# A change to a kernel

A Trainium2 kernel in raw Bass. Each change is traced through the code before it is run; then its result is given, and at the end why.

## The inputs

From the reference program:

~~~python
D_MODEL = 1024
BATCH = 1
SEQ = 1024
DEPTH = 1
CTX_LEN = 256
GRID_W = 64
POOL_WIDTH = D_MODEL
POOL_GROUPS = 4
POOL_GROUP_DIM = POOL_WIDTH // POOL_GROUPS
POOL_WINDOWS = (2, 4, 8, 16)
N_HEADS = 16
QK_NOPE = 128
QK_ROPE = 64
V_DIM = 128
Q_LORA = 256
KV_LORA = 128
MLA_WIDTH = N_HEADS * V_DIM
ROPE_THETA = 10000.0
Q_BLOCK = 128
NORM_EPS = 1e-6
IN_SPLITS = (POOL_WIDTH, POOL_WIDTH, Q_LORA, KV_LORA + QK_ROPE, MLA_WIDTH, D_MODEL, D_MODEL)
IN_WIDTH = sum(IN_SPLITS)
kernel_name = "hybrid_pool_mla_prefix_dit_block"
_drawn_inputs = setup_inputs
def setup_inputs(seed: int = 0) -> dict:
    key = jax.random.key(seed)
    ks = jax.random.split(key, 20)
    f32 = jnp.float32
    n = lambda k, shape, s: jax.random.normal(k, shape, f32) * s
    return {
        "x": n(ks[0], (BATCH, SEQ, D_MODEL), 1.0),
        "c": n(ks[1], (BATCH, D_MODEL), 1.0),
        "ctx": n(ks[2], (BATCH, CTX_LEN, D_MODEL), 1.0),
        "c_ctx": n(ks[3], (D_MODEL,), 1.0),
        "ada_w": n(ks[4], (DEPTH, D_MODEL, 3 * D_MODEL), D_MODEL ** -0.5),
        "ada_b": n(ks[5], (DEPTH, 3 * D_MODEL), 0.02),
        "norm_g": 1.0 + n(ks[6], (DEPTH, D_MODEL), 0.05),
        "w_in": n(ks[7], (DEPTH, D_MODEL, IN_WIDTH), D_MODEL ** -0.5),
        "b_gate": n(ks[8], (DEPTH, 2 * D_MODEL), 0.02),
        "w_pool": n(ks[9], (DEPTH, POOL_GROUPS, POOL_GROUP_DIM, POOL_GROUP_DIM), POOL_GROUP_DIM ** -0.5),
        "pool_scale": 1.0 + n(ks[10], (DEPTH, POOL_WIDTH), 0.1),
        "q_norm_g": 1.0 + n(ks[11], (DEPTH, Q_LORA), 0.05),
        "w_qb": n(ks[12], (DEPTH, Q_LORA, N_HEADS * (QK_NOPE + QK_ROPE)), Q_LORA ** -0.5),
        "kv_norm_g": 1.0 + n(ks[13], (DEPTH, KV_LORA), 0.05),
        "w_kvb": n(ks[14], (DEPTH, KV_LORA, N_HEADS * (QK_NOPE + V_DIM)), KV_LORA ** -0.5),
        "w_proj_pool": n(ks[15], (DEPTH, POOL_WIDTH, D_MODEL), POOL_WIDTH ** -0.5),
        "w_proj_mla": n(ks[16], (DEPTH, MLA_WIDTH, D_MODEL), MLA_WIDTH ** -0.5),
        "w_out": n(ks[17], (DEPTH, D_MODEL, D_MODEL), D_MODEL ** -0.5),
        "final_g": 1.0 + n(ks[18], (D_MODEL,), 0.05),
    }
def setup_inputs(seed=0):
    import zlib
    import numpy as np
    out = dict(_drawn_inputs(seed))
    spreads = {}
    factors = {'ctx': 8.0,
     'ada_b': 4.093,
     'norm_g': 2.679,
     'b_gate': 8.0,
     'q_norm_g': 8.0,
     'kv_norm_g': 8.0}
    for name, (base, spread) in spreads.items():
        noise = np.random.default_rng([zlib.crc32(name.encode()), seed]).standard_normal(out[name].shape)
        drawn = base * np.exp(spread * noise) if base else spread * noise
        out[name] = __import__('jax').numpy.asarray(drawn.astype(out[name].dtype))
    for name, factor in factors.items():
        out[name] = (out[name] * factor).astype(out[name].dtype)
    return out
~~~

## The kernel

This version passes the check below. Parts that the changes do not touch are left out, as marked.

~~~python
from contextlib import ExitStack
import concourse.bass as bass
from concourse import mybir
F32 = mybir.dt.float32
F32R = mybir.dt.float32r
BF16 = mybir.dt.bfloat16
ACT = mybir.ActivationFunctionType
ALU = mybir.AluOpType
AX_X = mybir.AxisListType.X
P = 128
D = 1024
KT = D // P
SEQ = 1024
CTX = 256
XT = SEQ // P
CT = CTX // P
KEYS = SEQ + CTX
NKT = KEYS // P
HALF = 512
NHALF = SEQ // HALF
QT = HALF // P
HEADS = 16
PAIRS = HEADS // 2
NOPE = 128
ROPE = 64
RH = ROPE // 2
VD = 128
QL = 256
QLT = QL // P
KVL = 128
LORA = QL + KVL + ROPE
MLA = HEADS * VD
WINDOWS = (2, 4, 8, 16)
GROUPS = len(WINDOWS)
PAD = max(WINDOWS) // 2
UW = SEQ + 2 * PAD
EPS = 1e-6
SCALE = float(NOPE + ROPE) ** -0.5
O_U = 0
O_GP = O_U + D
O_QA = O_GP + D
O_KV = O_QA + QL
O_GM = O_KV + KVL + ROPE
O_MP = O_GM + MLA
O_MM = O_MP + D
R_ADAB, R_NG, R_BG, R_PS, R_QG, R_C, R_CC, R_END = 0, 24, 32, 48, 56, 58, 66, 74
class Chip:
    pass
def mm3(nc, out, ah, al, bh, bl, first, last):
    nc.tensor.matmul(out, ah, bh, start=first, stop=False)
    nc.tensor.matmul(out, ah, bl, start=False, stop=False)
    return nc.tensor.matmul(out, al, bh, start=False, stop=last)
def loaded_as(nc, ctx, raw_name, name, shape):
# ... lines 54 to 59 stand in the diff
    nc.gpsimd.wait_ge(k.wH_rdy, n + 1)
    nc.gpsimd.tensor_tensor(k.wL[:, slot, :], k.wst[:, slot, :], k.wH[:, slot, :].bitcast(F32),
                            ALU.subtract).then_inc(k.wL_rdy, 1)
def stage_tokens(nc, k):
    GT = [(0, QT), (QT, QT), (XT, CT)]
    NG = len(GT)
    XB = 3
    XS = 6
    AS = 4
    assert XT + CT - XS == GT[0][1]
    with ExitStack() as ctx:
        def sb(name, shape, dt=F32):
            return ctx.enter_context(nc.sbuf_tensor(name, shape, dt))
        def sem(name):
            return ctx.enter_context(nc.semaphore(name))
        with ExitStack() as place:
            k.wH, k.wL = (place.enter_context(nc.sbuf_tensor(n, [P, 2, D], F32R)) for n in ("wH", "wL"))
        xs = sb("xs", [P, XS, D])
        vecs = sb("vecs", [R_END, P])
        junk = sb("junk", [P, D], BF16)
        wlH = sb("wlH", [P, KT, LORA], F32R)
        wl_raw, wlL = loaded_as(nc, ctx, "wl_raw", "wlL", [P, KT, LORA])
        vec4, hcH = loaded_as(nc, ctx, "vec4", "hcH", [P, KT, CTX])
        hcL = sb("hcL", [P, KT, CTX], F32R)
        htmp = sb("htmp", [P, 2, HALF])
        kcos = sb("kcos", [P, XT, RH])
        ksin = sb("ksin", [P, XT, RH])
        kvg = sb("kvg", [P, KVL])
        condT = sb("condT", [P, 2 * KT])
        cond = k.cond
        cond4 = sb("cond4", [P, KT, 4], F32R)
        modp = sb("modp", [P, 2 * KT, 2])
        mod = sb("mod", [P, 2 * KT, 2])
        gain = sb("gain", [P, KT, 2])
        ssq = sb("ssq", [P, XT + CT])
        rst = sb("rst", [P, XT + CT])
        rstd = sb("rstd", [P, XT + CT])
        lms = sb("lms", [P, XT + CT, 2])
        lsd = sb("lsd", [P, XT + CT, 2])
        lrs = sb("lrs", [P, XT + CT, 2])
        qn = sb("qn", [P, 2, QL])
        cn = sb("cn", [P, 2, KVL])
        rp1 = sb("rp1", [P, 2, ROPE])
        rp2 = sb("rp2", [P, 2, ROPE])
        kr = sb("kr", [P, 2, ROPE])
        krH = sb("krH", [P, 2, 2, ROPE], F32R)
# ... lines 106 to 113 stand in the diff
        ps_v = pb("ps_v")
        ps_x.append(ps_v)
        ps_row = [ps_p[0], ps_p[1], ps_t, ps_u]
        vec_in = sem("vec_in")
        tab_in = sem("tab_in")
        ada_in = [sem(f"ada_in{j}") for j in range(AS)]
        x_in = [sem(f"x_in{j}") for j in range(XS)]
        wl_in = sem("wl_in")
        vt_ps = sem("vt_ps")
        vt_rdy = sem("vt_rdy")
        th_rdy = sem("th_rdy")
        cond_rdy = sem("cond_rdy")
        ada_used = sem("ada_used")
        cond4H_rdy = sem("cond4H_rdy")
        cond4_rdy = sem("cond4_rdy")
        adaH_rdy = sem("adaH_rdy")
        adaL_rdy = sem("adaL_rdy")
        row_act = sem("row_act")
        row_dve = sem("row_dve")
        ada_ps = sem("ada_ps")
        modp_rdy = sem("modp_rdy")
        mod_rdy = sem("mod_rdy")
        gain_rdy = sem("gain_rdy")
        ssq_rdy = sem("ssq_rdy")
        rst_rdy = sem("rst_rdy")
        rstd_rdy = sem("rstd_rdy")
        xn_rdy = sem("xn_rdy")
        x_ps = sem("x_ps")
        hH_rdy = sem("hH_rdy")
        ht_rdy = sem("ht_rdy")
        hL_rdy = sem("hL_rdy")
        wlH_rdy = sem("wlH_rdy")
        wlL_rdy = sem("wlL_rdy")
        p_ps = sem("p_ps")
        lms_rdy = sem("lms_rdy")
        lsd_rdy = sem("lsd_rdy")
        lrs_rdy = sem("lrs_rdy")
        rope_step = sem("rope_step")
        lat_rdy = sem("lat_rdy")
        latH_rdy = sem("latH_rdy")
        latL_rdy = sem("latL_rdy")
        t_ps = sem("t_ps")
        tH_rdy = sem("tH_rdy")
        tL_rdy = sem("tL_rdy")
        block = ctx.enter_context(nc.Block())
        def x_tile(t):
            return k.x[t * P:(t + 1) * P, :] if t < XT else k.ctx[(t - XT) * P:(t - XT + 1) * P, :]
        def hslice(g, ft):
            t0, n = GT[g]
            if t0 < XT:
                return k.hH[:, ft, t0 * P:(t0 + n) * P], k.hL[:, ft, t0 * P:(t0 + n) * P], n * P
            return hcH[:, ft, :], hcL[:, ft, :], n * P
        def ada_slot(t, kt):
            s = kt % AS
            return t[:, 2 * s:2 * s + 2, :].rearrange("p a b -> p (a b)")
        @block.sync
        def _(sp):
# ... lines 171 to 204 left out
        def _(act):
            def ada_hi(kt):
                act.wait_ge(ada_in[kt % AS], 16 * (kt // AS + 1))
                nc.scalar.activation(ada_slot(k.hH, kt), ada_slot(k.h_raw, kt), ACT.Copy).then_inc(adaH_rdy, 1)
# ... lines 209 to 224 left out
            def modulate(g):
# ... lines 226 to 228 left out
                for ft in range(KT):
                    act.wait_ge(x_ps, KT * g + ft + 1)
                    hi, _, n = hslice(g, ft)
                    j = int(g == NG - 1)
                    nc.scalar.activation(hi, ps_x[(KT * g + ft) % XB][:, 0:n], ACT.Identity, scale=gain[:, ft, j:j + 1],
# ... lines 234 to 236 left out
            def latent_stats(t):
                act.wait_ge(p_ps, t + 1)
                ps = ps_p[t % 2]
# ... lines 240 to 261 left out
            def latent_T_hi(t):
                act.wait_ge(t_ps, t + 1)
                c = slice(t * P, (t + 1) * P)
# ... lines 265 to 303 left out
        def _(dve):
            nc.vector.memset(k.eps[:], EPS)
            dve.wait_ge(vt_ps, 1)
            nc.vector.tensor_copy(k.vt[:, 0:R_END], ps_v[:, 0:R_END]).then_inc(vt_rdy, 1)
# ... lines 308 to 325 left out
            def modulate(g):
                for ft in range(KT):
# ... lines 328 to 333 left out
                    j = int(g == NG - 1)
                    nc.vector.tensor_scalar(htmp[:, ft % 2, 0:n], ps_x[i % XB][:, 0:n], gain[:, ft, j:j + 1],
                                            mod[:, ft, j:j + 1], ALU.mult, ALU.add).then_inc(ht_rdy, 1)
# ... lines 337 to 340 left out
            def latents(t):
                s = t % 2
                a = 0 if t < XT else 1
                ps = ps_p[s]
# ... lines 345 to 379 left out
            def latents_T_lo(t):
                c = slice(t * P, (t + 1) * P)
# ... lines 382 to 390 left out
            for kt in range(KT):
# ... lines 392 to 394 left out
                nc.vector.tensor_tensor(ada_slot(k.hL, kt), ada_slot(k.h_raw, kt), ada_slot(k.hH, kt).bitcast(F32),
# ... lines 396 to 429 left out
        def _(pool):
            def modulated_lo(g):
                for ft in range(KT):
                    i = KT * g + ft
                    pool.wait_ge(ht_rdy, i + 1)
# ... lines 435 to 437 left out
            for g in range(NG):
                modulated_lo(g)
            pool.wait_ge(x_ps, NG * KT)
# ... lines 441 to 443 left out
        def _(pe):
            pe.wait_ge(vec_in, 16 * 8)
            nc.tensor.transpose(ps_v[:, 0:R_END], vecs[:], k.ident[0:R_END, 0:R_END]).then_inc(vt_ps, 1)
            pe.wait_ge(cond4_rdy, 1)
            for kt in range(KT):
                pe.wait_ge(adaL_rdy, kt + 1)
                for c in range(4):
                    cc = slice(c * HALF, (c + 1) * HALF)
                    nc.tensor.matmul(ps_row[c][0:4, :], cond4[:, kt, :], ada_slot(k.hH, kt)[:, cc], start=(kt == 0),
                                     stop=False)
                    last = nc.tensor.matmul(ps_row[c][0:4, :], cond4[:, kt, :], ada_slot(k.hL, kt)[:, cc],
                                            start=False, stop=(kt == KT - 1))
                last.then_inc(ada_used, 1)
            def transposes(g, ft):
                t0, n = GT[g]
                if ft == 0:
                    pe.wait_ge(xn_rdy, t0 + n)
                i = KT * g + ft
                if i >= XB:
                    pe.wait_ge(ht_rdy, i - XB + 1)
                for t in range(t0, t0 + n):
                    last = nc.tensor.transpose(ps_x[i % XB][:, (t - t0) * P:(t - t0 + 1) * P],
                                               xs[:, t % XS, ft * P:(ft + 1) * P], k.ident[:])
                last.then_inc(x_ps, 1)
            def project(t, g=None):
                w = LORA if t < XT else LORA - QL
                hi, lo = (k.hH, k.hL) if t < XT else (hcH, hcL)
                c = slice(t * P, (t + 1) * P) if t < XT else slice((t - XT) * P, (t - XT + 1) * P)
                if t >= 2:
                    pe.wait_ge(lat_rdy, t - 1)
                for kt in range(KT):
                    if t == 0:
                        pe.wait_ge(wlL_rdy, kt + 1)
                        pe.wait_ge(hL_rdy, kt + 1)
                    last = mm3(nc, ps_p[t % 2][:, 0:w], hi[:, kt, c], lo[:, kt, c], wlH[:, kt, LORA - w:],
                               wlL[:, kt, LORA - w:], kt == 0, kt == KT - 1)
                    if kt == KT - 1:
                        last.then_inc(p_ps, 1)
                    if g is not None:
                        transposes(g, kt)
            def turn(t):
                s = t % 2
                pe.wait_ge(latL_rdy, t + 1)
                if t:
                    pe.wait_ge(tL_rdy, t)
                if t < XT:
                    for i in range(QLT):
                        nc.tensor.transpose(ps_t[:, i * P:(i + 1) * P], qn[:, s, i * P:(i + 1) * P], k.ident[:])
                nc.tensor.transpose(ps_t[:, 2 * P:3 * P], cn[:, s, :], k.ident[:])
                nc.tensor.transpose(ps_t[:, 3 * P:4 * P], krH[:, s, :, :].rearrange("p a b -> p (a b)").bitcast(F32),
                                    k.ident[:])
                nc.tensor.transpose(ps_u[:, 0:P], krL[:, s, :, :].rearrange("p a b -> p (a b)").bitcast(F32),
                                    k.ident[:]).then_inc(t_ps, 1)
            for ft in range(XB):
                transposes(0, ft)
            pe.wait_ge(row_act, 1)
            pe.wait_ge(row_dve, 1)
            for o in range(2 * KT):
                last = nc.tensor.transpose(ps_ada[:, 4 * o:4 * o + 4],
                                           vec4[0:4, :, :].rearrange("p a b -> p (a b)")[:, o * P:(o + 1) * P],
                                           k.ident[0:4, 0:4])
            last.then_inc(ada_ps, 1)
            for ft in range(XB, KT):
                transposes(0, ft)
            for t in range(XT + CT):
                if t == QT:
                    pe.wait_ge(hL_rdy, 2 * KT)
                if t == XT:
                    pe.wait_ge(hL_rdy, 3 * KT)
# ... lines 513 to 518 stand in the diff
                      k.w_qb[:, bass.ds(h * (NOPE + ROPE), NOPE + ROPE)].rearrange("(a p) n -> p a n", p=P)
                      ).then_inc(k.wq_in[slot], 16)
    nc.sync.dma_start(k.wkv_st[:, slot, :], k.w_kvb[:, bass.ds(h * (NOPE + VD), NOPE + VD)]
                      ).then_inc(k.wq_in[slot], 16)
def load_rope(nc, k, half):
    c = slice(half * HALF, (half + 1) * HALF)
    nc.sync.dma_start(k.cs[:, 0, :], k.qcos_d[:, c]).then_inc(k.cs_in, 16)
    nc.sync.dma_start(k.cs[:, 1, :], k.qsin_d[:, c]).then_inc(k.cs_in, 16)
def stage_gates(nc, k):
    G_PER = HEADS // GROUPS
    G0 = KT
    GP0 = G0 + GROUPS * (G_PER + 1)
    MM0, MP0, PA0 = GP0 + KT, GP0 + 2 * KT, GP0 + 3 * KT
    UNITS = PA0 + KT
    GM = 2 * KT
    G_USES = 2 * G_PER + 4
    GPM = GM + GROUPS * G_USES
    MMM = GPM + 2 * KT
    GPH = KT + GROUPS * (G_PER + 3)
    assert UNITS % 2 == 0 and GM % 4 == 0 and G_USES % 4 == 0
    with ExitStack() as ctx:
        def sb(name, shape, dt=F32):
            return ctx.enter_context(nc.sbuf_tensor(name, shape, dt))
        def sem(name):
            return ctx.enter_context(nc.semaphore(name))
        wst, w_in = k.wst, k.w_in_sem
        wH, wL = k.wH, k.wL
        for name in ("wH", "wL"):
            sb(name + "_place", [P, 2, D])
        with ExitStack() as place:
            for name, shape in (("wq_st", [P, 2, QLT, NOPE + ROPE]), ("wkv_st", [P, 2, NOPE + VD]), ("cs", [P, 2, HALF])):
                k.__dict__[name] = place.enter_context(nc.sbuf_tensor(name, shape, F32))
        pA = sb("pA", [P, UW])
        pB = sb("pB", [P, UW])
        inv = sb("inv", [P, SEQ])
        up = sb("up", [P, KT, UW])
        dH = sb("dH", [P, 2, SEQ], F32R)
        dL = sb("dL", [P, 2, SEQ], F32R)
# ... lines 557 to 567 stand in the diff
        ones_rdy = sem("ones_rdy")
        gate_in = [sem("gate_in0"), sem("gate_in1")]
        gate_sum = sem("gate_sum")
        gate_ps = sem("gate_ps")
        gate_rdy = sem("gate_rdy")
        th_rdy = sem("th_rdy2")
        stored = k.stored
        inv_in = sem("inv_in")
        win = sem("win")
        d_rdy = sem("d_rdy")
        dH_rdy = sem("dH_rdy")
        dL_rdy = sem("dL_rdy")
        zp_rdy = sem("zp_rdy")
        zpH_rdy = sem("zpH_rdy")
        zpL_rdy = sem("zpL_rdy")
        thp_in = [sem("thp_in0"), sem("thp_in1")]
        block = ctx.enter_context(nc.Block())
        def w_cols(c0):
            return k.w_in[:, bass.ds(c0, P)].rearrange("(a p) n -> p a n", p=P)
        @block.sync
        def _(sp):
            def load(slot, src):
                sp.dma_start(wst[:, slot, :].rearrange("p (a n) -> p a n", a=KT), src).then_inc(w_in[slot], 16)
            with sp.Fori(1, KT // 2) as i:
                for b in range(2):
                    sp.wait_ge(wL_rdy, 2 * i + (b - 1))
                    load(b, w_cols((2 * i + b) * P + O_U))
            for g in range(GROUPS):
                if g:
                    sp.wait_ge(d_rdy, 2 * g)
                sp.dma_start(inv[:], k.pool_inv[g:g + 1, :].to_broadcast([P, SEQ])).then_inc(inv_in, 16)
                n = G0 + (G_PER + 1) * g
                with sp.Fori(0, G_PER // 2) as i:
                    for b in range(2):
                        sp.wait_ge(wL_rdy, 2 * i + (n + b - 1))
                        load((n + b) % 2, w_cols((2 * i + (G_PER * g + b)) * P + O_GM))
                n += G_PER
                sp.wait_ge(wL_rdy, n - 1)
                sp.dma_start(wst[:, n % 2, 0:2 * 2 * P].rearrange("p (a n) -> p a n", a=2),
                             k.w_pool[g].rearrange("(a p) n -> p a n", p=P)).then_inc(w_in[n % 2], 16)
            def pair(i, n0, off):
                for b in range(2):
                    sp.wait_ge(wL_rdy, 2 * i + (n0 + b - 1))
                    load(b, w_cols((2 * i + b) * P + off))
            for n0, off in ((GP0, O_GP), (MM0, O_MM)):
                with sp.Fori(0, KT // 2) as i:
                    pair(i, n0, off)
            sp.wait_ge(dL_rdy, KT)
            for kt in range(2):
                sp.dma_start((pA, pB)[kt][:, 0:D], k.ada_w[kt * P:(kt + 1) * P, 2 * D:3 * D]).then_inc(gate_in[kt], 16)
            with sp.Fori(0, KT // 2 - 1) as i:
                pair(i, MP0, O_MP)
# ... lines 620 to 631 left out
            for b in range(2):
                sp.wait_ge(wL_rdy, PA0 + b - 1)
# ... lines 634 to 636 left out
            with sp.Fori(0, KT // 2 - 1) as i:
                for b in range(2):
                    pool_tanh(i, b)
                    sp.wait_ge(wL_rdy, 2 * i + (PA0 + b + 1))
# ... lines 641 to 648 left out
        def _(pool):
            nc.gpsimd.memset(up[:, :, 0:PAD], 0.0)
            nc.gpsimd.memset(up[:, :, PAD + SEQ:UW], 0.0).then_inc(pads, 1)
            for n in range(2, UNITS):
                pool.wait_ge(used, n - 1)
                split_weights(nc, k, n % 2, n)
        @block.scalar
        def _(act):
            for g in range(GROUPS):
                for q in range(G_PER):
                    for h in range(2):
                        m = GM + G_USES * g + 2 * q + h
                        act.wait_ge((half_ps, used)[h], (KT + (G_PER + 3) * g, G0 + (G_PER + 1) * g)[h] + q + 1)
                        if g or q:
                            act.wait_ge(ev_dve, m - 1 if q else m - 5)
                        nc.scalar.activation(th[:, h, :], bank[m % 4][:], ACT.Tanh, scale=0.5).then_inc(th_rdy, 1)
# ... lines 665 to 667 left out
                    if q in (1, 2):
                        j = 2 * g + q - 1
                        act.wait_ge(d_rdy, j + 1)
                        if g:
                            act.wait_ge(used, G0 + (G_PER + 1) * g)
                        nc.scalar.activation(dH[:, q - 1, :], (pA if g % 2 else pB)[:, 0:SEQ], ACT.Copy
                                             ).then_inc(dH_rdy, 1)
            with act.Fori(0, KT // 2) as i:
                for b in range(2):
                    for h in range(2):
                        act.wait_ge((half_ps, used)[h], 2 * i + ((GPH, GP0)[h] + b + 1))
                        act.wait_ge(ev_dve, 4 * i + (GPM + 2 * b + h - 1))
                        nc.scalar.activation(th[:, h, :], bank[2 * b + h][:], ACT.Tanh, scale=0.5).then_inc(th_rdy, 1)
            act.wait_ge(zp_rdy, 2 * KT)
            for seg, (dst, bg) in enumerate(((k.th_d, KT), (k.thp_d, 0))):
                for j in range(KT):
                    for h in range(2):
                        r = seg * 2 * KT + 2 * j + h
                        act.wait_ge((half_ps, used)[h], (GPH, GP0)[h] + (seg + 1) * KT + j + 1)
                        act.wait_ge(stored[h], 16 * (HEADS + seg * KT + j))
                        nc.scalar.activation(ob[:, h, :], bank[r % 4][:], ACT.Tanh, scale=0.5,
# ... lines 689 to 691 left out
            act.wait_ge(used, PA0)
            for kt in range(KT):
                nc.scalar.activation(k.hH[:, kt, :], up[:, kt, PAD:PAD + SEQ], ACT.Copy).then_inc(zpH_rdy, 1)
# ... lines 695 to 701 left out
        def _(dve):
            nc.vector.memset(ones[:], 1.0).then_inc(ones_rdy, 1)
            dve.wait_ge(pads, 1)
            with dve.Fori(0, KT // 2) as i:
                for b in range(2):
                    for h in range(2):
                        dve.wait_ge((half_ps, used)[h], 2 * i + (b + 1))
                        nc.vector.tensor_copy(up[:, bass.ds(2 * i + b, 1), PAD + h * HALF:PAD + (h + 1) * HALF],
                                              bank[2 * b + h][:].unsqueeze(1)).then_inc(ev_dve, 1)
# ... lines 711 to 736 left out
            for g in range(GROUPS):
                for q in range(G_PER):
                    for h in range(2):
# ... lines 740 to 744 left out
                        nc.vector.scalar_tensor_tensor(out=ob[:, h, :], in0=th[:, h, :], scalar=1.0,
                                                       in1=bank[m % 4][:], op0=ALU.add, op1=ALU.mult
# ... lines 747 to 756 left out
                        pool_tile(g, 2 * g + q)
                for dt in range(2):
                    for h in range(2):
                        m = GM + G_USES * g + 2 * G_PER + 2 * dt + h
                        dve.wait_ge(*((used, G0 + (G_PER + 1) * (g + 1)) if dt and h else
                                      (half_ps, KT + (G_PER + 3) * g + G_PER + 2 * dt + h + 1)))
                        nc.vector.tensor_scalar(up[:, 2 * g + dt, PAD + h * HALF:PAD + (h + 1) * HALF], bank[m % 4][:],
                                                k.vt[:, R_PS + 2 * g + dt:R_PS + 2 * g + dt + 1], None,
                                                ALU.mult).then_inc(ev_dve, 1)
            for h in range(2):
                dve.wait_ge(stored[h], 16 * HEADS)
            with dve.Fori(0, KT // 2) as i:
                for b in range(2):
                    for h in range(2):
                        a = 2 * b + h
                        dve.wait_ge(th_rdy, 4 * i + (2 * HEADS + a + 1))
                        nc.vector.scalar_tensor_tensor(out=ob[:, h, :], in0=th[:, h, :], scalar=1.0,
                                                       in1=bank[a][:], op0=ALU.add, op1=ALU.mult).then_inc(ev_dve, 1)
                        dve.wait_ge(ev_dve, 4 * i + (GPM + a + 1))
                        t = up[:, bass.ds(2 * i + b, 1), PAD + h * HALF:PAD + (h + 1) * HALF]
                        nc.vector.scalar_tensor_tensor(out=t, in0=t, scalar=0.5, in1=ob[:, h, :].unsqueeze(1),
                                                       op0=ALU.mult, op1=ALU.mult).then_inc(zp_rdy, 1)
            for kt in range(KT):
                dve.wait_ge(gate_in[kt % 2], 16 * (kt // 2 + 1))
                row, c = (pA, pB)[kt % 2][:, 0:D], k.cond[:, kt, 0:1]
                if kt:
                    dve.wait_ge(gate_sum, kt)
                    nc.vector.scalar_tensor_tensor(out=inv[:], in0=row, scalar=c, in1=inv[:], op0=ALU.mult,
                                                   op1=ALU.add).then_inc(gate_sum, 1)
                else:
                    nc.vector.tensor_scalar(inv[:], row, c, None, ALU.mult).then_inc(gate_sum, 1)
            for kt in range(KT):
                dve.wait_ge(zpH_rdy, kt + 1)
                nc.vector.tensor_tensor(k.hL[:, kt, :], up[:, kt, PAD:PAD + SEQ], k.hH[:, kt, :].bitcast(F32),
                                        ALU.subtract).then_inc(zpL_rdy, 1)
            dve.wait_ge(gate_ps, 1)
            nc.vector.scalar_tensor_tensor(out=k.gateT[:], in0=ps_gate[:],
                                           scalar=0.5, in1=k.vt[:, R_ADAB + 2 * KT:R_ADAB + 3 * KT],
                                           op0=ALU.mult, op1=ALU.add).then_inc(gate_rdy, 1)
            with dve.Fori(0, KT // 2) as i:
                for b in range(2):
                    for h in range(2):
                        a = 2 * b + h
                        dve.wait_ge((half_ps, used)[h], 2 * i + ((GPH, GP0)[h] + 3 * KT + b + 1))
                        dve.wait_ge(thp_in[h], 32 * i + 16 * (b + 1))
                        dve.wait_ge(stored[h], 32 * i + 16 * (HEADS + 2 * KT + b))
                        nc.vector.scalar_tensor_tensor(out=ob[:, h, :], in0=th[:, h, :], scalar=1.0,
                                                       in1=bank[a][:], op0=ALU.add, op1=ALU.mult).then_inc(ev_dve, 1)
        @block.tensor
        def _(pe):
            def unit(slot, n, b0, free=None, free_at=0):
                pe.wait_ge(wL_rdy, n + 1)
# ... lines 809 to 826 stand in the diff
                with pe.Fori(0, G_PER // 2) as i:
                    for b in range(2):
                        unit((n + b) % 2, 2 * i + (n + b), 2 * b, ev_dve, 4 * i + (m + 2 * b - 3))
                n, m = n + G_PER, m + 2 * G_PER
                pe.wait_ge(wL_rdy, n + 1)
                pe.wait_ge(dL_rdy, 2 * g + 2)
                for dt in range(2):
                    for h in range(2):
                        pe.wait_ge(ev_dve, m + 2 * dt + h - 3)
                        for kt in range(2):
                            w = slice(kt * 2 * P + dt * P, kt * 2 * P + (dt + 1) * P)
                            c = slice(h * HALF, (h + 1) * HALF)
                            last = mm3(nc, bank[2 * dt + h][:], wH[:, n % 2, w], wL[:, n % 2, w], dH[:, kt, c],
                                       dL[:, kt, c], kt == 0, kt == 1)
                        last.then_inc(used if dt and h else half_ps, 1)
            units(GP0, ev_dve, GPM - 3)
            pe.wait_ge(ev_dve, MMM)
            for b in range(2):
                unit(b, MM0 + b, 2 * b)
            units(MM0, ev_act, -3, first=1)
            units(MP0, ev_act, 2 * KT - 3)
            pe.wait_ge(ev_act, 4 * KT)
            pe.wait_ge(ones_rdy, 1)
            pe.wait_ge(gate_sum, KT)
            for o in range(KT):
                last = nc.tensor.matmul(ps_gate[:, o:o + 1], inv[:, o * P:(o + 1) * P], ones[:], start=True, stop=True)
            last.then_inc(gate_ps, 1)
            pe.wait_ge(wL_rdy, PA0 + 1)
            for kt in range(KT):
                pe.wait_ge(zpL_rdy, kt + 1)
                for h in range(2):
                    w, c = slice(kt * P, (kt + 1) * P), slice(h * HALF, (h + 1) * HALF)
                    last = mm3(nc, bank[h][:], wH[:, 0, w], wL[:, 0, w], k.hH[:, kt, c], k.hL[:, kt, c],
                               kt == 0, kt == KT - 1)
                    if kt == KT - 1:
                        last.then_inc((half_ps, used)[h], 1)
            unit(1, PA0 + 1, 2)
            units(PA0, ev_dve, MMM - 3, first=1)
QCHUNKS = ((0, 512), (512, 1024), (1024, KEYS))
QKT = (((0, 1, 2), (3, 4), (5, 6), (7, 8, 9)),
       ((0, 1, 2), (3, 4, 5), (6, 7), (8, 9)),
       ((0, 1, 2), (3, 4, 5), (6, 7), (8, 9)),
       ((0, 1), (2, 3), (4, 5, 6), (7, 8, 9)))
M_PRO = 4
TAIL = ("R", "o", "y0", "y1", "y2", "y3", "y4", "R last", "y5", "o last", "y6", "y7",
        "h0", "h1", "h2", "h3", "h4", "h5", "h6", "h7")
def unit_products(j, kind):
    y = kind != "first"
    last = kind == "last"
    prev = ["R", "o"] * (y or j > 1)
    if j == 0:
        return [["rope"], prev, ["turn", "q"], ["absorb"]]
# ... lines 879 to 904 left out
def stage_attention(nc, k):
# ... lines 906 to 908 left out
    with ExitStack() as ctx:
        def sb(name, shape, dt=F32):
            return ctx.enter_context(nc.sbuf_tensor(name, shape, dt))
        def sem(name):
            return ctx.enter_context(nc.semaphore(name))
        with ExitStack() as place:
            k.wo_raw, k.woL = loaded_as(nc, place, "wo_raw", "woL", [P, KT, D])
            k.woH = place.enter_context(nc.sbuf_tensor("woH", [P, KT, D], F32R))
# ... lines 917 to 946 left out
        ps_s = ctx.enter_context(nc.psum_tensor("ps_s", [P, 3 * 512], F32))
        ps_pt = [ctx.enter_context(nc.psum_tensor(f"ps_pt{b}", [P, HALF], F32)) for b in range(2)]
        ps_o = ctx.enter_context(nc.psum_tensor("ps_o", [P, HALF], F32))
        ps_m = [ctx.enter_context(nc.psum_tensor(f"ps_m{b}", [P, HALF], F32)) for b in range(2)]
# ... lines 951 to 984 left out
        block = ctx.enter_context(nc.Block())
# ... lines 986 to 1011 left out
        def _(sp):
# ... lines 1013 to 1053 left out
            for b in range(2):
                f = slice(b * KT // 2, (b + 1) * KT // 2)
# ... lines 1056 to 1125 left out
        def _(act):
# ... lines 1127 to 1152 left out
            def rope_hi(r, half):
                act.wait_ge(tq_rdy, r + 1)
                c = slice(half * HALF, (half + 1) * HALF)
# ... lines 1156 to 1252 left out
        def _(dve):
            def lo(out, x, hi):
                return nc.vector.tensor_tensor(out, x, hi.bitcast(F32), ALU.subtract)
            def small(name, at, b, half=0, slot=0, hi=None, unit=None):
# ... lines 1257 to 1265 left out
                elif name == "R":
                    dve.wait_ge(m_ps, at + 1)
                    dve.wait_ge(sg_in, 16 * (unit + 1))
# ... lines 1269 to 1283 left out
            def rope_lo(r, half):
                dve.wait_ge(q2H_rdy, r + 1)
                c = slice(half * HALF, (half + 1) * HALF)
# ... lines 1287 to 1291 left out
            def maximum(u, j, qt, c):
                n = 4 * u + qt
                dve.wait_ge(s_chunk[c], n + 1)
                last = nc.vector.tensor_reduce(mx[:, j % 2, qt, c:c + 1], ps_s[:, slice(*QCHUNKS[c])], AX_X, ALU.max)
# ... lines 1296 to 1311 left out
            def body(i, kind):
                for j in range(4):
# ... lines 1314 to 1317 left out
                    def filler(name):
# ... lines 1319 to 1324 left out
                        small(name, at, b, half=(j + 1) % 2, slot=(j // 2 + 1) % 2, hi=hi, unit=w)
# ... lines 1326 to 1358 left out
            def tail(n):
                name = TAIL[n].split()[0]
                small(name, TAIL0 + n, (TAIL0 + n) % 2, unit=v if "last" in TAIL[n] else v - 1)
                if name[0] in "yh":
                    if name in ("y0", f"y{KT // 2}"):
                        dve.wait_ge(th_in_sem[int(name != "y0")], 16)
                    c = slice((name[0] == "h") * HALF, ((name[0] == "h") + 1) * HALF)
# ... lines 1366 to 1382 left out
        def _(pe):
            def small(name, at, b, half=0, slot=0, unit=None, ju=None):
# ... lines 1385 to 1391 left out
                elif name == "absorb":
                    for kt in range(QLT):
                        w = slice(kt * P, (kt + 1) * P)
                        last = mm3(nc, ps[:, w], opH[:, w], opL[:, w], opH[:, 2 * P:3 * P], opL[:, 2 * P:3 * P],
                                   True, True)
                elif name == "q":
                    for kt in range(QLT):
                        w = slice(kt * P, (kt + 1) * P)
                        c = slice(half * HALF, (half + 1) * HALF)
                        last = mm3(nc, ps[:], wcH[:, slot, w], wcL[:, slot, w], k.qnH[:, kt, c], k.qnL[:, kt, c],
                                   kt == 0, kt == QLT - 1)
                elif name == "rope":
                    for kt in range(QLT):
                        c = slice(half * HALF, (half + 1) * HALF)
                        last = mm3(nc, ps[:], wrH[:, kt, :, :].rearrange("p a b -> p (a b)"),
                                   wrL[:, kt, :, :].rearrange("p a b -> p (a b)"), k.qnH[:, kt, c], k.qnL[:, kt, c],
                                   kt == 0, kt == QLT - 1)
                elif name == "R":
                    pe.wait_ge(rinv_rdy, unit + 1)
# ... lines 1411 to 1413 left out
                elif name == "o":
                    pe.wait_ge(opL_rdy, unit + 1)
                    last = mm3(nc, ps[:], wvH[:, slot, :], wvL[:, slot, :], opH[:], opL[:], True, True)
                else:
                    y_half = int(name[0] == "h")
                    w = slice(int(name[1]) * P, (int(name[1]) + 1) * P)
                    for hp in range(2):
                        last = mm3(nc, ps[:], wpH[:, hp, w], wpL[:, hp, w], zH[:, hp, y_half, :], zL[:, hp, y_half, :],
                                   hp == 0, hp == 1)
                last.then_inc(m_ps, 1)
            def scores(j, qt, c):
                half, hp = j % 2, j // 2
                lo_, hi_ = QCHUNKS[c]
                t = slice(qt * P, (qt + 1) * P)
                t2 = slice(half * HALF + qt * P, half * HALF + (qt + 1) * P)
                kc = slice(lo_, hi_)
# ... lines 1430 to 1443 left out
            def values(v, kt):
# ... lines 1445 to 1447 left out
                mm3(nc, ps_o[:], k.ctokH[:, kt, :], k.ctokL[:, kt, :], ptH[:, kt % 2, :], ptL[:, kt % 2, :],
# ... lines 1449 to 1457 left out
            def body(i, kind):
                for j in range(4):
# ... lines 1460 to 1465 left out
                    def filler(name):
# ... lines 1467 to 1481 left out
                        elif name == "o":
                            pe.wait_ge(wvL_rdy, 2 * i + j // 2)
                            small(name, a, b, slot=(j // 2 + 1) % 2, unit=w)
                        elif name == "R":
                            small(name, a, b, unit=w, ju=j)
# ... lines 1487 to 1527 left out
            def tail(n):
                last = "last" in TAIL[n]
                small(TAIL[n].split()[0], TAIL0 + n, (TAIL0 + n) % 2, slot=1, unit=v if last else v - 1,
# ... lines 1531 to 1548 left out
def stage_output(nc, k):
    with ExitStack() as ctx:
        def sb(name, shape, dt=F32):
            return ctx.enter_context(nc.sbuf_tensor(name, shape, dt))
        def sem(name):
            return ctx.enter_context(nc.semaphore(name))
# ... lines 1555 to 1563 left out
        yp_in, yL = loaded_as(nc, ctx, "yp_in", "yL", [P, KT, SEQ])
        xr.append(sb("xr1", [P, D]))
        res = sb("res", [P, 2, D])
        fsq = sb("fsq", [P, XT, 3])
        ps_r = [ctx.enter_context(nc.psum_tensor(f"ps_r{b}", [P, HALF], F32)) for b in range(8)]
        ps_g = ps_r[6:8]
# ... lines 1570 to 1587 left out
        block = ctx.enter_context(nc.Block())
# ... lines 1589 to 1633 left out
        def _(dve):
# ... lines 1635 to 1641 left out
            for h in range(2):
                dve.wait_ge(gt_ps, h + 1)
                nc.vector.tensor_scalar(gate[:, h * HALF:(h + 1) * HALF], ps_g[h][:], 0.5, None, ALU.mult
                                        ).then_inc(gt_rdy, 1)
            dve.wait_ge(gt_rdy, 2)
            for t in range(XT):
                if t >= 2:
                    dve.wait_ge(out_done[t % 2], 16 * (t // 2))
                for h in range(2):
                    dve.wait_ge(r_ps, 2 * t + h + 1)
                    c = slice(h * HALF, (h + 1) * HALF)
# ... lines 1653 to 1667 left out
        def _(pe):
            for h in range(2):
                for f in range(QT):
                    ft = h * QT + f
                    last = nc.tensor.transpose(ps_g[h][:, f * P:(f + 1) * P],
                                               k.gateT[:, ft:ft + 1].to_broadcast([P, P]), k.ident[:])
                last.then_inc(gt_ps, 1)
            def product(n, kt):
                ts, c = slice(n // 2 * P, (n // 2 + 1) * P), slice(n % 2 * HALF, (n % 2 + 1) * HALF)
                return mm3(nc, ps_r[n % 8][:], yH[:, kt, ts], yL[:, kt, ts], woH[:, kt, c], woL[:, kt, c],
                           kt == 0, kt == KT - 1)
            for kt in range(KT):
                pe.wait_ge(yL_rdy, kt + 1)
                pe.wait_ge(woL_rdy, kt + 1)
                for n in range(6):
                    last = product(n, kt)
                    if kt == KT - 1:
                        last.then_inc(r_ps, 1)
            for n in range(6, 2 * XT):
                if n == 6:
                    pe.wait_ge(gt_rdy, 2)
                if n >= 8:
                    pe.wait_ge(r_read, n - 7)
                for kt in range(KT):
                    last = product(n, kt)
                last.then_inc(r_ps, 1)
def build_program(nc, k):
    with ExitStack() as ctx:
        def sb(name, shape, dt=F32):
            return ctx.enter_context(nc.sbuf_tensor(name, shape, dt))
        k.ident = sb("ident", [P, P])
        k.vt = sb("vt", [P, R_END])
        k.eps = sb("eps", [P, 1])
        k.qgs = sb("qgs", [P, QLT])
        k.bgh = sb("bgh", [P, 2 * KT])
        k.gateT = sb("gateT", [P, KT])
        k.cond = sb("cond", [P, KT, 2])
        k.woH_rdy, k.woL_rdy, k.yH_rdy = (ctx.enter_context(nc.semaphore(n)) for n in ("woH_rdy", "woL_rdy", "yH_rdy"))
        k.stored = [ctx.enter_context(nc.semaphore(f"stored{h}")) for h in range(2)]
        k.wq_in = [ctx.enter_context(nc.semaphore(f"wq_in{b}")) for b in range(2)]
        k.cs_in = ctx.enter_context(nc.semaphore("cs_in"))
        k.wo_in_sem = ctx.enter_context(nc.semaphore("wo_in_sem"))
        with ExitStack() as place:
            k.th_in, k.yH = loaded_as(nc, place, "th_in", "yH", [P, KT, SEQ])
        with ExitStack() as latents:
            def lat(name, shape, dt=F32R):
                return latents.enter_context(nc.sbuf_tensor(name, shape, dt))
            k.qnH = lat("qnH", [P, QLT, SEQ])
            k.qnL = lat("qnL", [P, QLT, SEQ])
            k.cH = lat("cH", [P, KEYS])
            k.cL = lat("cL", [P, KEYS])
            k.k2H = lat("k2H", [P, KEYS])
            k.k2L = lat("k2L", [P, KEYS])
            k.ctokH = lat("ctokH", [P, NKT, KVL])
            k.ctokL = lat("ctokL", [P, NKT, KVL])
            with ExitStack() as early:
                k.hH = early.enter_context(nc.sbuf_tensor("hH", [P, KT, SEQ], F32R))
                k.h_raw, k.hL = loaded_as(nc, early, "h_raw", "hL", [P, KT, SEQ])
# ... lines 1726 to 1731 stand in the diff
            stage_attention(nc, k)
        stage_output(nc, k)
def rope_tables():
    import numpy as np
    half = ROPE // 2
    inv = (1.0 / (np.float32(10000.0) ** (np.arange(0, half, 2, dtype=np.float32) / np.float32(half)))).astype(np.float32)
    t = np.arange(SEQ)
    ang = np.concatenate([(t // 64).astype(np.float32)[:, None] * inv, (t % 64).astype(np.float32)[:, None] * inv], axis=1)
    cos, sin = np.cos(ang).astype(np.float32), np.sin(ang).astype(np.float32)
    q_cos = np.tile(cos.T, (P // RH, 1))
    q_sin = np.concatenate([-sin.T, sin.T] * (P // ROPE), axis=0)
    return cos, sin, np.ascontiguousarray(q_cos), np.ascontiguousarray(q_sin)
def pool_counts():
    import numpy as np
    t = np.arange(SEQ)
    rows = [1.0 / (np.clip(t + w // 2, 0, SEQ) - np.clip(t - w // 2, 0, SEQ)).astype(np.float32) for w in WINDOWS]
    return np.stack(rows).astype(np.float32)
def kernel(x, c, ctx, c_ctx, ada_w, ada_b, norm_g, w_in, b_gate, w_pool, pool_scale, q_norm_g, w_qb,
           kv_norm_g, w_kvb, w_proj_pool, w_proj_mla, w_out, final_g):
    import numpy as np
    import concourse.bacc as bacc
    from concourse.bass_utils import run_bass_kernel_spmd
    nc = bacc.Bacc("TRN2", target_bir_lowering=False, num_devices=1)
    cos, sin, q_cos, q_sin = rope_tables()
    arrays = {
        "x": np.asarray(x).reshape(SEQ, D), "ctx": np.asarray(ctx).reshape(CTX, D),
        "c": np.asarray(c).reshape(KT, P), "c_ctx": np.asarray(c_ctx).reshape(KT, P),
        "ada_w": np.asarray(ada_w)[0], "ada_b": np.asarray(ada_b).reshape(3 * KT, P),
        "norm_g": np.asarray(norm_g).reshape(KT, P), "w_in": np.asarray(w_in)[0],
        "b_gate": np.asarray(b_gate).reshape(2 * KT, P), "w_pool": np.asarray(w_pool)[0],
        "pool_scale": np.asarray(pool_scale).reshape(KT, P), "q_norm_g": np.asarray(q_norm_g).reshape(QLT, P),
        "w_qb": np.asarray(w_qb)[0], "kv_norm_g": np.asarray(kv_norm_g).reshape(1, KVL),
        "w_kvb": np.asarray(w_kvb)[0], "w_proj_pool": np.asarray(w_proj_pool)[0],
        "w_proj_mla": np.asarray(w_proj_mla)[0], "w_out": np.asarray(w_out)[0],
        "final_g": np.asarray(final_g).reshape(1, D),
        "ident_d": np.eye(P, dtype=np.float32), "kcos_d": cos, "ksin_d": sin, "qcos_d": q_cos, "qsin_d": q_sin,
        "pool_inv": pool_counts(),
    }
    arrays = {n: np.ascontiguousarray(a) for n, a in arrays.items()}
    k = Chip()
    for n, a in arrays.items():
        k.__dict__[n] = nc.dram_tensor("in_" + n, a.shape, F32, kind="ExternalInput").ap()
    k.out = nc.dram_tensor("out", (SEQ, D), F32, kind="ExternalOutput").ap()
    k.sg_d = nc.dram_tensor("sg_scratch", (HEADS, P, SEQ), F32, kind="Internal").ap()
    k.yp_d = nc.dram_tensor("yp_scratch", (KT, P, SEQ), F32, kind="Internal").ap()
    k.thp_d = nc.dram_tensor("thp_scratch", (KT, P, SEQ), F32, kind="Internal").ap()
    k.th_d = nc.dram_tensor("th_scratch", (KT, P, SEQ), F32, kind="Internal").ap()
    build_program(nc, k)
    result = run_bass_kernel_spmd(nc, [{"in_" + n: a for n, a in arrays.items()}], core_ids=[0]).results[0]["out"]
    return result.reshape(1, SEQ, D)
~~~

## The check

Each version is built for the chip and then run in the instruction-level simulator with its race detector on. The run must end, and the outputs must be finite and agree with the reference within bounds. A version can fail by a data race, a semaphore race, a deadlock, NaN or inf, wrong values, a read of memory that it has not written, or a refusal by the build. The simulator fills memory that was never written with NaN and refuses most reads of bytes that still belong to an earlier tile.

## Change 1, to the kernel above

~~~diff
--- before.py
+++ after.py
@@ -54,6 +54,13 @@
     with nc.sbuf_tensor(raw_name, shape, F32) as raw:
         pass
     return raw, ctx.enter_context(nc.sbuf_tensor(name, shape, F32R))
+def unit_half(nc, k, out, slot, h):
+    c = slice(h * HALF, (h + 1) * HALF)
+    for kt in range(KT):
+        w = slice(kt * P, (kt + 1) * P)
+        last = mm3(nc, out[:], k.wH[:, slot, w], k.wL[:, slot, w], k.hH[:, kt, c], k.hL[:, kt, c], kt == 0,
+                   kt == KT - 1)
+    return last
 def split_weights(nc, k, slot, n):
     nc.gpsimd.wait_ge(k.w_in_sem[slot], (n - slot) * 8 + 16)
     nc.gpsimd.tensor_copy(k.wH[:, slot, :], k.wst[:, slot, :]).then_inc(k.wH_rdy, 1)
@@ -106,8 +113,8 @@
         krL = sb("krL", [P, 2, 2, ROPE], F32R)
         def pb(name):
             return ctx.enter_context(nc.psum_tensor(name, [P, 512], F32))
+        ps_x = [pb("ps_x0"), pb("ps_x1")]
         ps_ada = pb("ps_ada")
-        ps_x = [pb("ps_x0"), pb("ps_x1")]
         ps_p = [pb("ps_p0"), pb("ps_p1")]
         ps_t = pb("ps_t")
         ps_u = pb("ps_u")
@@ -513,6 +520,10 @@
                 project(t, {2: 1, 5: 2}.get(t))
                 if t:
                     turn(t - 1)
+            pe.wait_ge(ht_rdy, NG * KT)
+            pe.wait_ge(k.wL_rdy, 1)
+            for h in range(2):
+                unit_half(nc, k, ps_x[h], 0, h).then_inc((k.half_ps, k.used)[h], 1)
             turn(XT + CT - 1)
 def load_head(nc, k, h, slot):
     nc.sync.dma_start(k.wq_st[:, slot, :, :],
@@ -557,11 +568,11 @@
         th = sb("th", [P, 2, HALF])
         ob = sb("ob", [P, 2, HALF])
         ones = sb("ones", [P, 1])
+        bank = [ctx.enter_context(nc.psum_tensor(f"ps_g{i}", [P, HALF], F32)) for i in range(4)]
         ps_gate = ctx.enter_context(nc.psum_tensor("ps_gate", [P, KT], F32))
-        bank = [ctx.enter_context(nc.psum_tensor(f"ps_g{i}", [P, HALF], F32)) for i in range(4)]
         wL_rdy = k.wL_rdy
-        used = sem("w_used")
-        half_ps = sem("half_ps")
+        used = k.used
+        half_ps = k.half_ps
         ev_dve = sem("ev_dve")
         ev_act = sem("ev_act")
         pads = sem("pads")
@@ -809,18 +820,12 @@
                 for h in range(2):
                     if free is not None:
                         pe.wait_ge(free, free_at + h)
-                    c = slice(h * HALF, (h + 1) * HALF)
-                    for kt in range(KT):
-                        w = slice(kt * P, (kt + 1) * P)
-                        last = mm3(nc, bank[b0 + h][:], wH[:, slot, w], wL[:, slot, w], k.hH[:, kt, c], k.hL[:, kt, c],
-                                   kt == 0, kt == KT - 1)
-                    last.then_inc((half_ps, used)[h], 1)
+                    unit_half(nc, k, bank[b0 + h], slot, h).then_inc((half_ps, used)[h], 1)
             def units(n0, free, free_at, first=0):
                 with pe.Fori(first, KT // 2) as i:
                     for b in range(2):
                         unit(b, 2 * i + (n0 + b), 2 * b, free, 4 * i + (free_at + 2 * b))
-            for n in range(2):
-                unit(n, n, 2 * n)
+            unit(1, 1, 2)
             units(0, ev_dve, -3, first=1)
             for g in range(GROUPS):
                 n, m = G0 + (G_PER + 1) * g, GM + G_USES * g
@@ -1726,6 +1731,7 @@
                 k.wst = early.enter_context(nc.sbuf_tensor("wst", [P, 2, D], F32))
                 k.w_in_sem = [early.enter_context(nc.semaphore(f"w_in{b}")) for b in range(2)]
                 k.wH_rdy, k.wL_rdy = (early.enter_context(nc.semaphore(n)) for n in ("wH_rdy2", "wL_rdy2"))
+                k.half_ps, k.used = (early.enter_context(nc.semaphore(n)) for n in ("half_ps", "w_used"))
                 stage_tokens(nc, k)
                 stage_gates(nc, k)
             k.yacc = ctx.enter_context(nc.sbuf_tensor("yacc", [P, KT, SEQ], F32, side="right"))
~~~

### Trace

1. The diff, hunk by hunk.
 - Hunk 1 adds `unit_half`: eight `mm3` calls into a given PSUM tensor, reading `k.wH`, `k.wL`, `k.hH`, `k.hL`.
 - Hunk 2 allocates `ps_x0`, `ps_x1` before `ps_ada` in `stage_tokens`.
 - Hunk 3 adds, before `turn(XT + CT - 1)`, waits on `ht_rdy` and `k.wL_rdy`, then both halves of unit 0 into `ps_x[0]`, `ps_x[1]`, incrementing `k.half_ps` and `k.used`.
 - Hunk 4 allocates `bank` before `ps_gate` and takes `used`, `half_ps` from `k`.
 - Hunk 5 makes `unit` call `unit_half` and replaces the loop over n = 0, 1 by `unit(1, 1, 2)`.
 - Hunk 6 creates the two semaphores in `early`.

2. Is the helper the same arithmetic as the removed loop? For h = 0, c = 0:512. For kt = 0..7, w = 128kt:128kt+128, `start` is true at kt = 0 only and `stop` at kt = 7. In `mm3` only the first of the three products carries `start=first`. In gates, `wH, wL = k.wH, k.wL`, so the operands are identical. Each output is [128, 512] fp32, which is 2 KiB, one bank. The 24 products per half return the last matmul, and `.then_inc((half_ps, used)[h], 1)` lands on it. Same legality, same values.

3. Which banks do the names hold? In tokens the new order is ps_x0 = 0, ps_x1 = 1, ps_ada = 2, ps_p0 = 3, ps_p1 = 4, ps_t = 5, ps_u = 6, ps_v = 7: eight banks, as before. `build_program` opens no PSUM tensor outside. In gates, bank[0..3] = 0..3 and ps_gate takes 4. So `bank[0]` is the place of `ps_x[0]` and `bank[1]` that of `ps_x[1]`. With the old order, ps_gate would have held bank 0 and bank[0] bank 1; both reorders are needed and both are made. ps_gate still shares its bank with no live gates tensor, so its `start=True` matmuls clear no other group's bits.

4. Are the two ps_x banks free when unit 0 starts? The last transposes have i = 16..23, and i % 3 gives 21 → ps_x[0], 22 → ps_x[1], 23 → ps_v. They are issued in `project(5, 2)`. The wait is `pe.wait_ge(ht_rdy, NG * KT)`, that is 24. DVE increments `ht_rdy` once per (g, ft) on the `tensor_scalar` that reads the bank, 3 * 8 = 24 in all, so DVE's read of i = 21 and 22 is over.

5. What of ScalarE's read of the same banks, in `nc.scalar.activation(hi, ps_x[(KT * g + ft) % XB]...`? The DVE wait lines before its read (328 to 333) are left out. The transposes themselves, however, reuse a bank on `ht_rdy` alone: i = 3 waits for 1 and overwrites ps_x[0], which ScalarE also read for i = 0. That reuse rests on `ht_rdy` covering the ScalarE read. The Trainium skill's PSUM page forbids ScalarE and VectorE on one bank and quadrant together, so the two reads have to be ordered. PE has also waited `hL_rdy` 24 at t = XT, and the low part subtracts the `hH` that ScalarE produced. For g = 2 the subtraction needs the high part from that very bank read. No access remains open on what is printed.

6. Are the moving operands complete? Unit 0 reads `k.hH`, `k.hL` over all eight kt and columns 0:1024. Groups 0 and 1 cover tiles 0..3 and 4..7. PE waited `hL_rdy` at 2 * KT = 16 at t = 4 and 24 at t = 8. Pool's increments are in order of i, so 16 covers both groups, high parts included. Group 2 writes hcH/hcL, not these. No printed later writer in tokens touches hH or hL; the `ada_slot` uses ended before the modulation that writes over them.

7. Who writes the weights of slot 0? Gates' Pool starts at `for n in range(2, UNITS)` and gates' sync at `sp.Fori(1, KT // 2)`, so units 0 and 1 are loaded and split in tokens; the split sits after `pool.wait_ge(x_ps, NG * KT)` in lines left out. In `split_weights`, the `wL` subtraction waits `wH_rdy` n + 1 and increments `wL_rdy`, so `wL_rdy >= 1` means slot 0 of both is written. Unit 1 goes to slot 1, disjoint.

8. Do `wH`/`wL` share bytes with something still live? They are opened in `place`, closed, and `xs` is opened at the same point: wH and wL are 8192 bytes each, 16384 together, and xs is 6 * 4096 = 24576. All overlap lies in xs slots 0..3. Pool writes only after x_ps = 24, when every transpose of xs is done. Unit 0 reads no xs and adds no writer, so nothing new clashes.

9. Can PE waiting for `wL_rdy` before `turn(9)` close a cycle? Pool needs x_ps 24 (issued at t = 5), its own 24 low parts, and the weight DMA. PE issued all x_ps increments earlier. The printed Pool sequence has no wait on t_ps, tH_rdy or tL_rdy; the sync lines are left out, but no printed line makes the load of `wst`, which is its own buffer, depend on the last turn. ScalarE and DVE may stop at t_ps 10 meanwhile, yet ht_rdy 24 was reached by PE's wait of hL_rdy 24 already. At p_ps 10, the last projection is issued before unit 0, so latents(9) proceeds. No cycle appears.

10. Does unit 0 conflict with the concurrent work? latents(9) read ps_p1 (bank 4); latent transposes of t = 8 read ps_t, ps_u (5, 6). Unit 0 writes 0 and 1. `turn(9)` then waits `latL_rdy` 10 and `tL_rdy` 9 as before. The writes are on disjoint banks.

11. Do the counts continue correctly? Before: unit 0 raised half_ps to 1 and used to 1, then unit 1 to 2 and 2. Now the first pair comes from tokens and `unit(1, 1, 2)` waits wL_rdy 2, writing bank[2], bank[3]. DVE at i = 0, b = 0 waits half_ps 1 for bank[0] and used 1 for bank[1]; at b = 1, 2 and 2. `units(0, ev_dve, -3, first=1)` at i = 1, b = 0 waits ev_dve 1 and 2, the evacuation of bank[0] and bank[1]; at i = 3, b = 1, h = 1 it waits 12 - 3 + 2 + 1 = 12, the twelfth evacuation, of unit 2's successor pair's bank[3]. Unchanged constants.
 Correction in wording: the twelfth evacuation is that of unit 5's second half (12 = 2 * 6), and it frees bank[3] for unit 7. The number holds.

12. Is slot 0 of wH protected from unit 2's split? Gates' Pool at n = 2 waits used >= 1, raised by the last matmul of unit 0's h = 1. The Trainium skill's TensorE page says matmuls complete in program order, so that increment covers h = 0 as well. Sync at i = 1, b = 0 waits wL_rdy 1 before reloading wst slot 0.

13. Do the semaphores survive the stage change? Both are entered in `early`, which encloses both stages, like `wL_rdy`, so closing tokens' stack does not release them. PE is the only printed incrementer of each. The names occur once now. Two more live semaphores in tokens stay under the 256 on the core, of which some are reserved.

14. Is bank[0] read in gates without a write under its name? The bytes of banks 0 and 1 were written by `start=True` products via ps_x and by no one since; unit 1 writes 2 and 3. These are static addresses, and the bytes are initialised. Banks 2 and 3 were ps_ada and ps_p0; unit 1 begins behind the first block. In the old layout unit 1 wrote ps_p0 and ps_p1 across the same boundary, with only wL_rdy 2 as its wait, so the boundary must already drain ps_p0's reader; ps_ada's result was consumed long before through mod and gain.

15. Weighing: the riskiest new access is unit 0's write into ps_x[0] and ps_x[1] during tokens, read in gates as bank[0] and bank[1]. It is closed by `pe.wait_ge(ht_rdy, NG * KT)` and the matching first-place allocation in both stages. The residue is in unseen sync and wait lines. The forecast is a pass.

Verdict before the run: it passes the check (chance of passing: 88 in 100).

### Result

The version read memory that it had not written, or went out of bounds.

~~~text
RuntimeError: Attempt to read data for psum tensor ps_g0 (id: 9) accessed memory that's potentially conflicting with
  - ps_x0 (line 115, 
~~~

## Trying a fix

The message refuses a read of `ps_g0` (id: 9) because its bytes still belong to `ps_x0`; line 115 is `pb`'s `return` and belongs to `ps_x0`. The text is cut after it. Unit 0 now writes through `unit_half(nc, k, ps_x[h], 0, h)`. Gates then opens `ps_g0` on the same bank 0, and `unit(1, 1, 2)` writes only `bank[2]` and `bank[3]`. DVE's first `tensor_copy` reads `bank[0]`, which no instruction has written under that name. `bank[1]` over `ps_x1` has the same fault. Replacing the loop over n = 0, 1 by `unit(1, 1, 2)` set it off. Equal addresses do not suffice here: writer and reader need one tensor. `early` encloses both stages, so the two banks belong there; copying or recomputing would undo the change.

~~~diff
--- before.py
+++ after.py
@@ -114,5 +114,5 @@
         def pb(name):
             return ctx.enter_context(nc.psum_tensor(name, [P, 512], F32))
-        ps_x = [pb("ps_x0"), pb("ps_x1")]
+        ps_x = list(k.unit0_ps)
         ps_ada = pb("ps_ada")
         ps_p = [pb("ps_p0"), pb("ps_p1")]
@@ -569,5 +569,5 @@
         ob = sb("ob", [P, 2, HALF])
         ones = sb("ones", [P, 1])
-        bank = [ctx.enter_context(nc.psum_tensor(f"ps_g{i}", [P, HALF], F32)) for i in range(4)]
+        bank = k.unit0_ps + [ctx.enter_context(nc.psum_tensor(f"ps_g{i}", [P, HALF], F32)) for i in range(2, 4)]
         ps_gate = ctx.enter_context(nc.psum_tensor("ps_gate", [P, KT], F32))
         wL_rdy = k.wL_rdy
@@ -1733,4 +1733,5 @@
                 k.wH_rdy, k.wL_rdy = (early.enter_context(nc.semaphore(n)) for n in ("wH_rdy2", "wL_rdy2"))
                 k.half_ps, k.used = (early.enter_context(nc.semaphore(n)) for n in ("half_ps", "w_used"))
+                k.unit0_ps = [early.enter_context(nc.psum_tensor(f"ps_x{b}", [P, HALF], F32)) for b in range(2)]
                 stage_tokens(nc, k)
                 stage_gates(nc, k)
~~~

Unit 0 is written and read through the same two tensors, so no read crosses a change of owner. Tokens holds 2 + 6 = 8 banks, gates 2 + 2 + 1 = 5, and `early` closes before attention takes its eight. `list` keeps `ps_x.append(ps_v)` out of the shared list. Counts and waits stay unchanged. The remaining risk is a race or wait in left-out lines that the early stop hid; it looks small. Chance of passing: 90 in 100.

The patched version passed the check.

The run confirms the shared owner: `ps_x[0]`, `ps_x[1]` and `bank[0]`, `bank[1]` are now the same tensors, on the places they had before. The instructions and waits are the same, so the patch only satisfies the ownership check; it was not run on a chip. It gives up no part of the change. The cause says "copying or recomputing would undo the change"; a copy made in tokens would keep unit 0 there.

## Why change 1 failed

The deciding rule is the stated check: most reads of bytes that still belong to an earlier tile are refused, whatever the address. In the kernel before the change, `unit(n, n, 2 * n)` for n = 0 wrote `bank[0]` and `bank[1]` under their own names ahead of DVE's copy.

The printed order already puts writer and reader on the same two banks, so a chip would likely read the intended sums; only the checker objects. No chip run was made.

The trace in hindsight. Step 14 asked the right question, "Is bank[0] read in gates without a write under its name?", and answered it with the physical bytes: "These are static addresses, and the bytes are initialised." It assumed that being initialised is enough, although the check as stated also asks whose bytes they are. The new `psum_tensor(f"ps_g{i}", ...)` in gates, with `unit(1, 1, 2)` as the first PE write, was there to be read before the run. Step 15 then named this very access and closed it with a wait and matching places, neither of which transfers ownership.

Step 3 is also wrong that "both reorders are needed". In the old order `ps_ada` took bank 0 and `ps_x0`, `ps_x1` took 1 and 2, while `ps_gate` took 0 and `bank[0]`, `bank[1]` took 1 and 2. The places matched already. In the patched version both stages take the two tensors from `early`, so their agreement does not rest on either order. The counts of 24 for `ht_rdy` and of 1, 2 and 12 for `ev_dve` hold.

To carry over. When a change moves a write across a stage boundary, check that the later read goes through the same tensor handle that was written. For most reads, matching addresses and a correct semaphore do not pass this check if the reader's tensor was allocated anew and those bytes have not been written through it.
